# A change to a kernel

A Trainium2 kernel in Tile for eight cores. Each change is traced through the code before it is run; then its result is given, and at the end why.

## The inputs

From the reference program:

~~~python
D_MODEL = 2048
BATCH = 1
SEQ = 256
DEPTH = 1
HEAD_DIM = 128
LRU_BLOCKS = 6
LRU_BD = 128
LRU_W = LRU_BLOCKS * LRU_BD
LRU_C = 8.0
CONV_W = 4
SWA_HEADS = 6
SWA_W = SWA_HEADS * HEAD_DIM
DILATED_PATTERNS = ((128, 1), (512, 4), (2048, 16))
SB_HEADS = 4
SB_W = SB_HEADS * HEAD_DIM
MIX_W = LRU_W + SWA_W + SB_W
IN_W = 2 * LRU_W + 3 * SWA_W + 3 * SB_W
Q_BLOCK = 128
REL_BUCKETS = 32
REL_MAX_DIST = 2048
PEER_HEADS = 8
PEER_NKEYS = 128
PEER_EXPERTS = PEER_NKEYS * PEER_NKEYS
PEER_DQ = 256
PEER_TOPK = 16
TOK_BLOCK = 128
NEG_INF = -1e30
EPS = 1e-6
kernel_name = "hybrid_lru_dilated_stickbreak_peer_block"
_drawn_inputs = setup_float32
def setup_float32(seed: int = 0) -> dict:
    key = jax.random.key(0)
    ks = jax.random.split(key, 24)
    D = D_MODEL
    f32 = jnp.float32
    def nrm(k, shape, s):
        return jax.random.normal(k, shape, f32) * s
    u = jax.random.uniform(ks[13], (DEPTH, LRU_W), f32, minval=0.9, maxval=0.999)
    sig = u ** (1.0 / LRU_C)
    lam = jnp.log(sig) - jnp.log1p(-sig)
    return {
        "x": nrm(ks[0], (BATCH, SEQ, D), 1.0),
        "c": nrm(ks[1], (BATCH, D), 1.0),
        "w_mod": nrm(ks[2], (DEPTH, D, 6 * D), 0.5 * D ** -0.5),
        "b_mod": nrm(ks[3], (DEPTH, 6 * D), 0.02),
        "norm_mix": 1.0 + nrm(ks[4], (DEPTH, D), 0.02),
        "norm_ffn": 1.0 + nrm(ks[5], (DEPTH, D), 0.02),
        "w_in": nrm(ks[6], (DEPTH, D, IN_W), D ** -0.5),
        "conv_w": nrm(ks[7], (DEPTH, CONV_W, LRU_W), CONV_W ** -0.5),
        "conv_b": nrm(ks[8], (DEPTH, LRU_W), 0.02),
        "lru_w_rec": nrm(ks[9], (DEPTH, LRU_BLOCKS, LRU_BD, LRU_BD), LRU_BD ** -0.5),
        "lru_b_rec": nrm(ks[10], (DEPTH, LRU_W), 0.02),
        "lru_w_in": nrm(ks[11], (DEPTH, LRU_BLOCKS, LRU_BD, LRU_BD), LRU_BD ** -0.5),
        "lru_b_in": nrm(ks[12], (DEPTH, LRU_W), 0.02),
        "lru_lambda": lam,
        "rel_bias": nrm(ks[14], (REL_BUCKETS, SWA_HEADS), 0.1),
        "gnorm_lru": 1.0 + nrm(ks[15], (DEPTH, LRU_W), 0.02),
        "gnorm_swa": 1.0 + nrm(ks[16], (DEPTH, SWA_W), 0.02),
        "gnorm_sb": 1.0 + nrm(ks[17], (DEPTH, SB_W), 0.02),
        "w_out": nrm(ks[18], (DEPTH, MIX_W, D), MIX_W ** -0.5),
        "peer_wq": nrm(ks[19], (DEPTH, D, PEER_HEADS * PEER_DQ), D ** -0.5),
        "peer_subkeys": nrm(ks[20], (DEPTH, PEER_HEADS, 2, PEER_NKEYS, PEER_DQ // 2), (PEER_DQ // 2) ** -0.5),
        "peer_u": nrm(ks[21], (DEPTH, PEER_EXPERTS, D), D ** -0.5),
        "peer_v": nrm(ks[22], (DEPTH, PEER_EXPERTS, D), 1.0),
        "final_norm": 1.0 + nrm(ks[23], (D,), 0.02),
    }
def setup_float32(seed=0):
    import zlib
    import numpy as np
    out = dict(_drawn_inputs(seed))
    spreads = {}
    factors = {'norm_mix': 3.73,
     'conv_b': 2.819,
     'lru_b_rec': 31.574,
     'lru_b_in': 24.613,
     'rel_bias': 3.337,
     'gnorm_lru': 96.27,
     'gnorm_swa': 99.625,
     'gnorm_sb': 124.255,
     'final_norm': 23.201,
     'norm_ffn': 18.718}
    for name, (base, spread) in spreads.items():
        noise = np.random.default_rng([zlib.crc32(name.encode()), seed]).standard_normal(out[name].shape)
        drawn = base * np.exp(spread * noise) if base else spread * noise
        out[name] = jnp.asarray(drawn.astype(out[name].dtype))
    for name, factor in factors.items():
        out[name] = (out[name] * factor).astype(out[name].dtype)
    return out
def setup_inputs():
    return {k: jnp.asarray(v).astype(jnp.bfloat16) for k, v in setup_float32(0).items()}
~~~

## The kernel

This version passes the check below. Parts that the changes do not touch are left out, as marked.

~~~python
import numpy as np
import concourse.bass as bass
from concourse import mybir
from concourse.kernels.custom_comms.mesh import (
    tile_mesh_allgather_device,
    tile_mesh_alltoall_device,
    tile_mesh_reducescatter_device,
)
AF = mybir.ActivationFunctionType
ALU = mybir.AluOpType
BF = mybir.dt.bfloat16
F32 = mybir.dt.float32
U32 = mybir.dt.uint32
AX = mybir.AxisListType.X
GROUPS = [list(range(8))]
EPS = 1e-6
SCALE = 128.0 ** -0.5
def input_shard_spec():
    ax = ("core_a", "core_b", "hbm")
    return {
        "w_out": (None, None, ax),
        "peer_wq": (None, None, ax),
        "peer_subkeys": (None, ax, None, None, None),
        "peer_u": (None, ax, None),
        "peer_v": (None, ax, None),
    }
def _bias_tables():
    dist = 255 - np.arange(512)
    d = np.maximum(dist, 0)
    large = 16 + (np.log(np.maximum(d, 1) / 16) / np.log(2048 / 16) * 16).astype(np.int32)
    large = np.minimum(large, 31)
    bucket = np.where(d < 16, d, large)
    mult = (d <= 128).astype(int) + ((d % 4 == 0) & (d <= 512)) + ((d % 16 == 0) & (d <= 2048))
    ok = (dist >= 0) & (mult > 0)
    onehot = np.zeros((32, 512), np.float32)
    onehot[bucket[ok], np.arange(512)[ok]] = 1.0
    row = np.where(ok, np.log(np.maximum(mult, 1)), -1e30).astype(np.float32)[None, :]
    return onehot, row
def kernel(tc, ins, outs):
    nc = tc.nc
    V, S, P, T = nc.vector, nc.scalar, nc.gpsimd, nc.tensor
# ... lines 42 to 50 left out
    c_iota = nc.inline_tensor(np.tile(np.arange(128, dtype=np.float32), (128, 1)), name="c_iota")
# ... lines 52 to 56 left out
    with es:
        cst = es.enter_context(tc.sbuf_pool(name="cst", bufs=1))
        ps = es.enter_context(tc.psum_pool(name="ps", bufs=1))
        dr = es.enter_context(tc.tile_pool(name="dr", bufs=1, space=bass.MemoryType.DRAM))
        def bank(name="mm", bufs=5):
            return ps.tile([128, 512], F32, name="mm", tag="mm", bufs=bufs)
        def tbank():
            return ps.tile([128, 1024], BF, name="tp", tag="tp", bufs=3)
        ident = cst.tile([128, 128], F32, name="ident")
        identb = cst.tile([128, 128], BF, name="identb")
        iota = cst.tile([128, 128], F32, name="iota")
        iotab = cst.tile([128, 128], BF, name="iotab")
        ones = cst.tile([128, 128], F32, name="ones")
        onesb = cst.tile([128, 1], BF, name="onesb")
        zeros = cst.tile([128, 256], F32, name="zeros")
        par0 = cst.tile([32, 128], BF, name="par0")
        par = cst.tile([32, 128], BF, name="par")
        pv = cst.tile([128, 64], F32, name="pv")
# ... lines 75 to 80 left out
        def SL(slot, shape, dt=BF):
            return b8p.tile(shape, dt, name=f"s{slot}", tag=f"s{slot}", bufs=1)
        def LL(slot, shape, dt=BF):
            return l8p.tile(shape, dt, name=f"l{slot}", tag=f"l{slot}", bufs=1)
        early_cm = tc.sbuf_pool(name="early", bufs=1)
        early = early_cm.__enter__()
        wz = early.tile([128, 512], BF, name="wz")
        V.memset(wz[:], 0.0)
        def rows(ap, n):
            return ap.rearrange("(r p) -> r p", p=128)
        D = nc.sync.dma_start
# ... lines 92 to 97 left out
        G_ = P.dma_start
        wrec = cst.tile([128, 128], BF, name="wrec")
        wgin = cst.tile([128, 128], BF, name="wgin")
        sbm = early.tile([128, 2, 256], F32, name="sbm")
        relb = cst.tile([32, 1], BF, name="relb")
        ohb = early.tile([32, 512], BF, name="ohb")
        mrow = early.tile([1, 512], F32, name="mrow")
        flip = cst.tile([128, 128], F32, name="flip")
        sk = cst.tile([128, 2, 128], BF, name="sk")
        xs = cst.tile([128, 2, 256], BF, name="xs")
# ... lines 108 to 121 left out
        def bulk(out, in_, depth=6, after=None, flight=flight, **kw):
            d = nc.sync.dma_start(out=out, in_=in_, **kw)
            if after is not None:
                tc.add_manual_dep(
# ... lines 126 to 129 left out
            if len(flight) >= depth:
                tc.add_manual_dep(
# ... lines 132 to 137 left out
        for tb in range(2):
            for q in range(4):
                bulk(xt[:, tb, q * 512:(q + 1) * 512], ins["x"][0, tb * 128:(tb + 1) * 128, q * 512:(q + 1) * 512])
        def load_mod(s, tl):
            w = tl([128, 16, 256])
            for kk in range(0, 16, 2):
                bulk(w[:, kk:kk + 2, :], wmod[:, kk:kk + 2, s, bass.ds(pid * 256, 256)])
            return w
# ... lines 146 to 161 left out
        wo = LL(1, [128, 16, 256])
        wov = ins["w_out"][0].rearrange("(k p) c -> p k c", p=128)
        for kk in range(0, 16, 2):
            bulk(wo[:, kk:kk + 2, :], wov[:, kk:kk + 2, :])
        wm2 = [load_mod(2, lambda sh: SL(12, sh))]
        uv = ins["peer_u"][0].rearrange("(e p) d -> p e d", p=128)
        vw = ins["peer_v"][0].rearrange("(e p) d -> p e d", p=128)
        uTs, uns, vvs = {}, {}, {}
        def load_pair(dst, slot, src, pr):
            dst[pr] = SL(slot, [128, 2, 2048])
            for e2 in range(2):
                for qq in range(4):
                    bulk(dst[pr][:, e2, qq * 512:(qq + 1) * 512], src[:, pr * 2 + e2, qq * 512:(qq + 1) * 512])
        load_pair(uns, 9, uv, 0)
        wm2 += [load_mod(3, lambda sh: SL(0, sh)), load_mod(4, lambda sh: LL(4, sh))]
        msched = tc.manual_schedule(engines={mybir.EngineType.PE, mybir.EngineType.DVE, mybir.EngineType.Activation})
        msched.__enter__()
        V.tensor_copy(identb[:], ident[:])
        pt0 = tbank()
        T.transpose(pt0[:, 0:32], par0[:], identb[0:32, 0:32])
        V.tensor_copy(pv[:, 0:32], pt0[:, 0:32])
        def col(i, n=1):
            return pv[:, i:i + n]
        csf = cst.tile([128, 16], F32, name="csf")
        cth = cst.tile([128, 16], F32, name="cth")
        cs2 = cst.tile([128, 16, 2], BF, name="cs2")
        S.activation(cth[:], col(0, 16), AF.Tanh, scale=0.5)
        V.scalar_tensor_tensor(csf[:], cth[:], 1.0, col(0, 16), ALU.add, ALU.mult)
        V.tensor_scalar(csf[:], csf[:], 0.5, None, ALU.mult)
        V.tensor_copy(cs2[:, :, 0], csf[:])
        V.tensor_tensor(cs2[:, :, 1], csf[:], cs2[:, :, 0], ALU.subtract)
        def xn_group(k2):
            b = bank()
            for kk in range(2):
                k = k2 * 2 + kk
                for tb in range(2):
                    o = b[:, kk * 256 + tb * 128:kk * 256 + (tb + 1) * 128]
                    T.matmul(o, xt[:, tb, k * 128:(k + 1) * 128], dg[:, tb, 0, :], start=True, stop=False)
                    T.matmul(o, xt[:, tb, k * 128:(k + 1) * 128], dg[:, tb, 1, :], start=False, stop=True)
            dst = xnTs[k2 // 4][:, (k2 % 4) * 2:(k2 % 4) * 2 + 2, :].rearrange("p a b -> p (a b)")
            (S.copy if k2 % 2 else V.tensor_copy)(dst, b[:])
        def mod_piece(w, ns, base, dst, between=None):
            mp = bank()
            for s in range(ns):
                if between:
                    between(s)
                for j in range(2):
                    o = (s * 2 + j) * 2
                    for k in range(16):
                        T.matmul(mp[:, o:o + 2], w[s][:, k, j * 128:(j + 1) * 128], cs2[:, k, :],
                                 start=(k == 0), stop=(k == 15))
            t = cst.tile([128, ns * 2], F32, name=f"modt{base}")
            v = mp[:, 0:ns * 4].rearrange("p (a b) -> p a b", b=2)
            V.tensor_tensor(t[:], v[:, :, 0], pv[:, base:base + ns * 2], ALU.add)
            return V.tensor_tensor(dst, v[:, :, 1], t[:], ALU.add)
        def f32t(name, shape, pool=early):
            return pool.tile(shape, F32, name=name)
        bb = bank()
        T.matmul(bb[0:1, :], relb[:], ohb[:], start=True, stop=True)
        eps_now = []
        def fetch_sqrt(late):
            z0 = cst.tile([128, 1], F32, name="z0", tag="z0", bufs=2)
            ep = cst.tile([128, 1], F32, name="ep", tag="ep", bufs=2)
            S.activation(z0[:], late, AF.Sqrt, scale=0.0)
            V.tensor_scalar(ep[:], z0[:], EPS, None, ALU.add)
            eps_now.append(ep)
        def rstd_of(ss, width, nd, name):
            t = cst.tile([128, width], F32, name=name + "v")
            r = cst.tile([128, width], F32, name=name)
            S.activation(t[:], ss, AF.Sqrt, scale=1.0 / nd, bias=eps_now[-1][:])
            V.reciprocal(r[:], t[:])
            return r
        xss = cst.tile([128, 2], F32, name="xss")
        hhi = SL(4, [128, 16, 256])
        xsq2 = hhi[:].rearrange("p a b -> p (a b)")[:, 2048:4096]
        xsq = hhi[:].rearrange("p a b -> p (a b)")[:, 0:2048]
        S.activation(xsq, xt[:, 0, :], AF.Square, accum_out=xss[:, 0:1])
        V.scalar_tensor_tensor(xsq2, xt[:, 1, :], 1.0, xt[:, 1, :], ALU.mult, ALU.mult, accum_out=xss[:, 1:2])
        xr = cst.tile([128, 2], F32, name="xr")
        V.tensor_scalar(xr[:], xss[:], 1.0 / 2048, EPS, ALU.mult, ALU.add)
        S.activation(xr[:], xr[:], AF.Sqrt)
        V.reciprocal(xr[:], xr[:])
        dgf = early.tile([128, 2, 128], F32, name="dgf")
        dg = early.tile([128, 2, 2, 128], BF, name="dg")
        for tb in range(2):
            V.tensor_scalar(dgf[:, tb, :], ident[:], xr[:, tb:tb + 1], None, ALU.mult)
            V.tensor_copy(dg[:, tb, 0, :], dgf[:, tb, :])
            V.tensor_tensor(dg[:, tb, 1, :], dgf[:, tb, :], dg[:, tb, 0, :], ALU.subtract)
        V.tensor_tensor(mrow[:], bb[0:1, :], mrow[:], ALU.add)
        bscr = dr.tile([1, 512], F32, name="bscr")
        G_(out=bscr[:], in_=mrow[:])
        Mr = f32t("Mr", [128, 2, 256])
        for tb in range(2):
# ... lines 255 to 260 left out
        G_(out=sk[:], in_=ins["peer_subkeys"][0, 0].rearrange("c k d -> k c d"))
        xnTs = [SL(2 + i, [128, 8, 256], F32) for i in range(2)]
        wb = bank()
        for _ in range(10):
            T.matmul(wb[:], wz[:, 0:128], wz[:], start=True, stop=True)
        mine = cst.tile([128, 4], F32, name="mine")
        def xn_some(s):
            for k2 in ((0, 1, 2, 3, 4) if s == 0 else (5, 6, 7)):
                xn_group(k2)
            if s == 0:
                T.transpose(pt[:, 0:32], par[:], identb[0:32, 0:32])
                V.tensor_copy(pv[:, 32:64], pt[:, 0:32])
        pt = tbank()
        got_mod = mod_piece(wm1, 2, 32, mine[:], between=xn_some)
        modall = cst.tile([128, 8, 4], F32, name="modall")
        tile_mesh_allgather_device(tc, modall[:], mine[:], "R p f -> S p R f", replica_groups=GROUPS)
        sp = cst.tile([128, 4], F32, name="sp")
        S.activation(sp[:, 0:1], col(51), AF.Softplus, scale=-1.0)
        V.tensor_scalar(sp[:, 1:2], sp[:, 0:1], -4.0, None, ALU.mult)
        V.tensor_scalar(sp[:, 2:3], sp[:, 0:1], 4.0, None, ALU.mult)
        hb = cst.tile([128, 2], F32, name="hb")
        V.tensor_scalar(hb[:], pv[:, 49:51], 0.5, None, ALU.mult)
        Acol = cst.tile([128, 8, 2], F32, name="Acol")
        Bcol = cst.tile([128, 8, 2], F32, name="Bcol")
        V.scalar_tensor_tensor(Acol[:], modall[:, :, 2:4], 1.0, col(16, 16).rearrange("p (a b) -> p a b", b=2), ALU.add, ALU.mult)
        V.tensor_copy(Bcol[:], modall[:, :, 0:2])
        hlo = SL(5, [128, 16, 256])
        Af = Acol[:].rearrange("p a b -> p (a b)")
        Bf = Bcol[:].rearrange("p a b -> p (a b)")
        def xk(k):
            return xnTs[k // 8][:, k % 8, :]
        for k in range(16):
            if k % 3 == 2:
# ... lines 294 to 296 left out
        V.tensor_copy(iotab[:], iota[:])
        def zT(w, o, lo=None):
            src = hlo if lo else hhi
            for k in range(16):
                T.matmul(o, w[:, k, :], src[:, k, :], start=(k == 0 and not lo), stop=(k == 15 and lo is not False))
        def zN(w, o, tbs=(0, 1)):
            for tb in tbs:
                for k in range(16):
                    T.matmul(o[:, tb * 128:(tb + 1) * 128], hhi[:, k, tb * 128:(tb + 1) * 128], w[:, k, :],
                             start=(k == 0), stop=(k == 15))
        ysq = early.tile([128, 4, 128], BF, name="ysq")
        yabx = cst.tile([128, 260], F32, name="yabx")
        yab = yabx[:, 0:256].bitcast(BF).rearrange("p (a f) -> p a f", a=2)
        vN = early.tile([128, 2, 2, 128], BF, name="vN")
        fA_ = [f32t(f"fA{i}", [128, 264]) for i in range(11)]
        def wt(m):
            return wzs[m // 2][:, :, m % 2, :]
# ... lines 314 to 316 left out
        with tc.If(pid < 6) as role:
# ... lines 318 to 320 left out
            xcb = early.tile([128, 256], BF, name="xcb")
            qkT = f32t("qkT", [128, 512])
            sts = [f32t(f"st{tb}", [128, 4]) for tb in range(2)]
            Pns = [early.tile([128, 256], BF, name=f"Pn{tb}") for tb in range(2)]
# ... lines 325 to 331 left out
            for k in range(16):
                hf = early.tile([128, 256], F32, name="hf", tag="hf", bufs=8)
# ... lines 334 to 336 left out
                else:
                    S.activation(hf[:], xk(k), AF.Identity, scale=Af[:, k:k + 1], bias=Bf[:, k:k + 1])
                    (V if k % 4 == 1 else P).tensor_tensor(hlo[:, k, :], hf[:], hhi[:, k, :], ALU.subtract)
            gp = bank()
            T.matmul(gp[:, 0:256], wrec[:], xcb[:], start=True, stop=True)
            T.matmul(gp[:, 256:512], wgin[:], xcb[:], start=True, stop=True)
            zT(wt(3), ga)
            zT(wt(1), z_b[:, 0:256], lo=True)
            zT(wt(2), z_k[:, 0:256], lo=True)
            S.activation(thr, gp[:, 0:256], AF.Tanh, scale=0.5, bias=hb[:, 0:1])
            S.activation(thi, gp[:, 256:512], AF.Tanh, scale=0.5, bias=hb[:, 1:2])
            S.activation(a_, thr, AF.Exp, scale=sp[:, 1:2], bias=sp[:, 1:2])
            S.activation(tl, thr, AF.Tanh, scale=sp[:, 2:3], bias=sp[:, 2:3])
            S.activation(gg, ga, AF.Square)
            V.scalar_tensor_tensor(gx, thi, 1.0, xc, ALU.add, ALU.mult)
            V.tensor_tensor(u_, a_, a_, ALU.mult)
            V.scalar_tensor_tensor(u_, u_, 1.0, tl, ALU.add, ALU.mult)
            V.tensor_scalar(gg, gg, 0.044715, 1.0, ALU.mult, ALU.add)
            V.tensor_tensor(gg, ga, gg, ALU.mult)
            S.activation(qkT[:, 0:256], z_b[:, 0:256], AF.Copy, scale=SCALE)
            S.activation(gg, gg, AF.Tanh, scale=0.7978845608028654)
            S.activation(u_, u_, AF.Sqrt)
            V.tensor_copy(qkT[:, 256:512], z_k[:, 0:256])
            z_v = bank()
            zN(wt(4), z_v[:, 0:256], tbs=(0,))
            lbs = []
            for tb in range(2):
                n = (tb + 1) * 128
                lb = bank()
                T.matmul(lb[:, 0:n], flip[:], Mr[:, tb, 0:n], start=True, stop=False)
                T.matmul(lb[:, 0:n], qkT[:, tb * 128:(tb + 1) * 128], qkT[:, 256:256 + n], start=False, stop=True)
                lbs.append(lb)
            V.scalar_tensor_tensor(u_, u_, 0.5, gx, ALU.mult, ALU.mult)
            for tb in range(2):
                n = (tb + 1) * 128
                st = sts[tb]
                V.reduce_max(st[:, 0:1], lbs[tb][:, 0:n], AX)
                V.tensor_scalar(st[:, 1:2], st[:, 0:1], -1.0, None, ALU.mult)
            for tb in range(2):
                n = (tb + 1) * 128
                L, st = fA_[8 + tb], sts[tb]
                S.activation(L[:, 0:n], lbs[tb][:, 0:n], AF.Exp, bias=st[:, 1:2], accum_out=st[:, 2:3])
            V.scalar_tensor_tensor(gg, gg, 1.0, ga, ALU.add, ALU.mult)
            for tb in range(2):
                n = (tb + 1) * 128
# ... lines 382 to 385 left out
            pT = early.tile([128, 384], BF, name="pT", tag="pT", bufs=2)
            zN(wt(4), z_v[:, 0:256], tbs=(1,))
            for i3, (tb, s2) in enumerate(((0, 0), (1, 0), (1, 1))):
                T.transpose(tpb[:, i3 * 128:(i3 + 1) * 128], Pns[tb][:, s2 * 128:(s2 + 1) * 128], identb[:])
            V.tensor_copy(pT[:], tpb[:, 0:384])
            S.copy(vN[:, 0, :, :].rearrange("p b c -> p (b c)"), z_v[:, 0:256])
            V.tensor_tensor_scan(xc, a_, u_, 0.0, ALU.mult, ALU.add)
            V.scalar_tensor_tensor(gx, xc, 0.5, gg, ALU.mult, ALU.mult)
            S.activation(ysq[:, 0:2, :].rearrange("p a b -> p (a b)"), gx, AF.Square)
            ybp = bank()
            for i3, (tb, s2) in enumerate(((0, 0), (1, 0), (1, 1))):
                T.matmul(ybp[:, tb * 128:(tb + 1) * 128], vN[:, 0, s2, :], pT[:, i3 * 128:(i3 + 1) * 128], start=(s2 == 0), stop=(s2 == tb))
            V.tensor_scalar(yab[:, 0, :], gx, col(52), None, ALU.mult)
            V.tensor_scalar(yab[:, 1, :], ybp[:, 0:256], col(53), None, ALU.mult)
            S.activation(ysq[:, 2:4, :].rearrange("p a b -> p (a b)"), ybp[:, 0:256], AF.Square)
        with role.Else():
            zq = [bank() for _ in range(2)]
            zk = [bank() for _ in range(2)]
            qc = f32t("qkT", [128, 512])
            kc = f32t("kc", [128, 512])
            def wb_(m):
                return wzb[m // 2][:, :, m % 2, :]
            Abs = {}
            lofs = (0, 128)
            def sb_scores(i):
                lc = bank()
                for tb in range(2):
                    n = (tb + 1) * 128
                    T.matmul(lc[:, lofs[tb]:lofs[tb] + n], qc[:, i * 256 + tb * 128:i * 256 + (tb + 1) * 128], kc[:, i * 256:i * 256 + n], start=True, stop=True)
                for tb in range(2):
                    n = (tb + 1) * 128
                    om, cp = fA_[2 * (2 * i + tb)], fA_[2 * (2 * i + tb) + 1]
                    S.activation(om[:, 0:n], lc[:, lofs[tb]:lofs[tb] + n], AF.Tanh, scale=0.5 * SCALE)
                    V.tensor_scalar(om[:, 0:n], om[:, 0:n], -0.5, 0.5, ALU.mult, ALU.add)
                    V.tensor_tensor(om[:, 0:n], om[:, 0:n], sbm[:, tb, 0:n], ALU.max)
                    P.memset(cp[:, n:n + 1], 1.0)
                    V.tensor_tensor_scan(cp[:, 0:n][:, ::-1], om[:, 0:n][:, ::-1], zeros[:, 0:n], 1.0, ALU.mult, ALU.add)
                    Ab = early.tile([128, 256], BF, name=f"Ab{i}{tb}")
                    V.tensor_tensor(Ab[:, 0:n], cp[:, 1:n + 1], cp[:, 0:n], ALU.subtract)
                    Abs[i, tb] = Ab
            pTs = {}
            def probs_T(i):
                tpb = tbank()
                for i3, (tb, s2) in enumerate(((0, 0), (1, 0), (1, 1))):
                    T.transpose(tpb[:, i3 * 128:(i3 + 1) * 128], Abs[i, tb][:, s2 * 128:(s2 + 1) * 128], identb[:])
                pTs[i] = early.tile([128, 384], BF, name="pT", tag="pT", bufs=2)
                V.tensor_copy(pTs[i][:], tpb[:, 0:384])
            def sb_out(i):
                ycp = bank()
                for i3, (tb, s2) in enumerate(((0, 0), (1, 0), (1, 1))):
                    T.matmul(ycp[:, tb * 128:(tb + 1) * 128], vN[:, i, s2, :], pTs[i][:, i3 * 128:(i3 + 1) * 128], start=(s2 == 0), stop=(s2 == tb))
                S.activation(ysq[:, 2 * i:2 * i + 2, :].rearrange("p a b -> p (a b)"), ycp[:, 0:256], AF.Square)
                V.tensor_scalar(yab[:, i, :], ycp[:, 0:256], col(59 + i), None, ALU.mult)
            for i in range(2):
                zT(wb_(i), zq[i][:, 0:256])
                S.copy(qc[:, i * 256:(i + 1) * 256], zq[i][:, 0:256])
                zT(wb_(2 + i), zk[i][:, 0:256])
                (S.copy if i == 0 else V.tensor_copy)(kc[:, i * 256:(i + 1) * 256], zk[i][:, 0:256])
                if i == 0:
                    z2 = bank()
                sb_scores(i)
            zN(wb_(4), z2[:, 0:256])
# ... lines 448 to 456 left out
        msched.__enter__()
        sp_ = bank()
        for i in range(4):
            T.matmul(sp_[:, i:i + 1], ysq[:, i, :], onesb[:], start=True, stop=True)
        V.tensor_copy(yabx[:, 256:260], sp_[:, 0:4])
        yabx_all = LL(3, [128, 8, 260], F32)
        yaball = yabx_all[:, :, 0:256].bitcast(BF).rearrange("p r (a f) -> p r a f", a=2)
        tile_mesh_allgather_device(tc, yabx_all[:], yabx[:], "R p f -> S p R f", replica_groups=GROUPS)
        def u_transpose(e, shared=True, by=None):
            if e % 2 == 0:
                uTs[e // 2] = SL((1, 2, 3, 4, 5, 0, 11, 8)[e // 2], [128, 2, 16, 128])
            un = uns[e // 2][:, e % 2, :]
            for half in range(2):
                tpb = tbank()
                for kk in range(8):
                    k = half * 8 + kk
                    T.transpose(tpb[:, kk * 128:(kk + 1) * 128], un[:, k * 128:(k + 1) * 128], identb[:])
                dst = uTs[e // 2][:, e % 2, half * 8:(half + 1) * 8, :].rearrange("p a b -> p (a b)")
                (by or (V.tensor_copy if half == 0 and shared else S.copy))(dst, tpb[:])
            if e in (1, 3):
                load_pair(uns, 9 + e // 2, uv, 6 + e // 2)
        fetch_sqrt(yabx[:, 256:257])
        mine2 = cst.tile([128, 6], F32, name="mine2")
        u_transpose(0, by=V.tensor_copy)
        mod_piece(wm2[:1], 1, 36, mine2[:, 0:2])
        def row_bcast(*cs, evac=True):
            b = bank()
            n = 256 * len(cs)
            ds = []
            for i, c2 in enumerate(cs):
                for j in range(2):
                    d = cst.tile([128, 128], F32, name="dgt", tag="dgt", bufs=4)
                    V.tensor_scalar(d[:], ident[:], c2[:, j:j + 1], None, ALU.mult)
                    ds.append(d)
            for i, d in enumerate(ds):
                T.matmul(b[:, i * 128:(i + 1) * 128], ones[:], d[:], start=True, stop=True)
            row = cst.tile([128, n], F32, name="row", tag=f"row{n}", bufs=2)
            if evac:
                S.copy(row[:], b[:, 0:n])
                return row
            return lambda: (S.copy(row[:], b[:, 0:n]), row[:])[1]
        for pr in range(1, 3):
            load_pair(uns, 9 + pr, uv, pr)
        wq = LL(2, [128, 16, 256])
        wqv = ins["peer_wq"][0].rearrange("(k p) c -> p k c", p=128)
        for kk in range(0, 16, 2):
            bulk(wq[:, kk:kk + 2, :], wqv[:, kk:kk + 2, :])
        for pr in range(3, 6):
            load_pair(uns, 11 - pr, uv, pr)
        wm3 = [load_mod(5, lambda sh: SL(12, sh))]
        late0 = cst
        yss_in = yabx_all[:, :, 256:260]
        gs = cst.tile([128, 3, 2], F32, name="gs")
        V.reduce_sum(gs[:, 0:2, :].rearrange("p a t -> p (a t)"), yss_in[:, 0:6, :].rearrange("p r f -> p f r"), AX)
        V.reduce_sum(gs[:, 2, :], yss_in[:, 6:8, :].rearrange("p r (a t) -> p t r a", t=2), mybir.AxisListType.XY)
        V.tensor_scalar(gs[:, 2, :], gs[:, 2, :], 768.0 / 512.0, None, ALU.mult)
        gr = rstd_of(gs[:].rearrange("p a b -> p (a b)"), 6, 768, "gr")
        x1 = cst.tile([128, 2, 256], F32, name="x1")
        x1s = cst.tile([128, 2], F32, name="x1s")
        ob_c = bank()
        obs = []
        for tb in range(2):
            ob = bank()
            for r in range(6):
                T.matmul(ob[:, 0:256], yaball[:, r, 0, tb * 128:(tb + 1) * 128], wo[:, r, :], start=(r == 0), stop=(r == 5))
            for r in range(6):
                T.matmul(ob[:, 256:512], yaball[:, r, 1, tb * 128:(tb + 1) * 128], wo[:, 6 + r, :], start=(r == 0), stop=(r == 5))
            for h in range(4):
                T.matmul(ob_c[:, tb * 256:(tb + 1) * 256], yaball[:, 6 + h // 2, h % 2, tb * 128:(tb + 1) * 128], wo[:, 12 + h, :], start=(h == 0), stop=(h == 3))
            obs.append(ob)
        g1r = row_bcast(mine2[:, 0:2], evac=False)
        mxs = [late0.tile([128, 256], F32, name=f"mx{tb}") for tb in range(2)]
        for tb in range(2):
            S.activation(mxs[tb][:], obs[tb][:, 0:256], AF.Copy, scale=gr[:, tb:tb + 1])
        g1b = g1r()
        for tb in range(2):
            mx, ob = mxs[tb], obs[tb]
            V.scalar_tensor_tensor(mx[:], ob[:, 256:512], gr[:, 2 + tb:3 + tb], mx[:], ALU.mult, ALU.add)
            V.scalar_tensor_tensor(mx[:], ob_c[:, tb * 256:(tb + 1) * 256], gr[:, 4 + tb:5 + tb], mx[:], ALU.mult, ALU.add)
        for tb in range(2):
            mx, E = mxs[tb], (P, V)[tb]
            E.tensor_tensor(mx[:], mx[:], g1b, ALU.mult)
            E.tensor_tensor(x1[:, tb, :], mx[:], xs[:, tb, :], ALU.add)
        mod_piece(wm2[1:3], 2, 38, mine2[:, 2:6])
        for tb in range(2):
            S.activation(mxs[tb][:], x1[:, tb, :], AF.Square, accum_out=x1s[:, tb:tb + 1])
        u_transpose(1, shared=False)
        A2c = cst.tile([128, 2], F32, name="A2c")
        V.scalar_tensor_tensor(A2c[:], mine2[:, 4:6], 1.0, col(44, 2), ALU.add, ALU.mult)
        A2b = row_bcast(A2c[:])[:]
        x1sall = cst.tile([128, 8, 2], F32, name="x1sall")
        tile_mesh_allgather_device(tc, x1sall[:], x1s[:], "R p f -> S p R f", replica_groups=GROUPS)
        for tb in range(2):
            V.tensor_tensor(mxs[tb][:], x1[:, tb, :], A2b, ALU.mult)
        x1t = cst.tile([128, 2], F32, name="x1t")
        V.reduce_sum(x1t[:], x1sall[:].rearrange("p r f -> p f r"), AX)
        x1r = rstd_of(x1t[:], 2, 2048, "x1r")
        h2T = late0.tile([128, 2, 256], BF, name="h2T")
        wb2 = bank()
        for _ in range(6):
            T.matmul(wb2[:], identb[:], wo[:, 0:2, :].rearrange("p a b -> p (a b)"), start=True, stop=True)
        hps = [bank() for _ in range(2)]
        for tb in range(2):
            d = cst.tile([128, 128], F32, name="dgt", tag="dgt", bufs=4)
            V.tensor_scalar(d[:], ident[:], x1r[:, tb:tb + 1], None, ALU.mult)
            for j in range(2):
                T.matmul(hps[j][:, tb * 128:(tb + 1) * 128], mxs[tb][:, j * 128:(j + 1) * 128], d[:], start=True, stop=True)
        S.activation(h2T[:, 0, :], hps[0][:, 0:256], AF.Identity, bias=mine2[:, 2:3])
        V.tensor_scalar(h2T[:, 1, :], hps[1][:, 0:256], mine2[:, 3:4], None, ALU.add)
        h2all = LL(4, [128, 8, 2, 256])
        tile_mesh_allgather_device(tc, h2all[:], h2T[:], "R p a f -> S p R a f", replica_groups=GROUPS)
        early_cm.__exit__(None, None, None)
        for e in range(2, 7):
            u_transpose(e)
        h2k = h2all[:].rearrange("p r a f -> p (r a) f")
        actg = LL(0, [128, 16, 256])
        act_ps = {}
        def expert_act(e):
            if e % 2 == 0:
                act_ps[0] = bank()
            ap_ = act_ps[0]
            for k in range(16):
                T.matmul(ap_[:, (e % 2) * 256:(e % 2 + 1) * 256], uTs[e // 2][:, e % 2, k, :], h2k[:, k, :], start=(k == 0), stop=(k == 15))
            if e % 2:
                S.activation(actg[:, e - 1:e + 1, :].rearrange("p a b -> p (a b)"), ap_[:], AF.Gelu_apprx_tanh)
        rt = es.enter_context(tc.sbuf_pool(name="rt", bufs=1))
        skT = rt.tile([128, 2, 128], F32, name="skT")
        tps = tbank()
        for cc in range(2):
            T.transpose(tps[:, cc * 128:(cc + 1) * 128], sk[:, cc, :], identb[:])
        V.tensor_copy(skT[:].rearrange("p a b -> p (a b)"), tps[:, 0:256])
        qp = bank()
        for cc in range(2):
            for k in range(16):
                T.matmul(qp[:, cc * 256:(cc + 1) * 256], wq[:, k, cc * 128:(cc + 1) * 128], h2k[:, k, :], start=(k == 0), stop=(k == 15))
        qT = rt.tile([128, 2, 256], F32, name="qT")
        V.tensor_copy(qT[:].rearrange("p a b -> p (a b)"), qp[:])
        u_transpose(7, shared=False)
        scp = bank()
        for tb in range(2):
            for cc in range(2):
                i = tb * 2 + cc
                T.matmul(scp[:, i * 128:(i + 1) * 128], qT[:, cc, tb * 128:(tb + 1) * 128], skT[:, cc, :], start=True, stop=True)
        sc = rt.tile([128, 4, 128], F32, name="sc")
        V.tensor_copy(sc[:].rearrange("p a b -> p (a b)"), scp[:])
        def step(e):
            if e + 8 < 16:
                u_transpose(e + 8, shared=False)
            expert_act(e)
            for pr, slot in {4: [(1, 7)], 5: [(2, 6)], 7: [(3, 9), (5, 1)], 9: [(4, 10), (6, 2), (7, 3), (0, 4)]}.get(e, []):
                load_pair(vvs, slot, vw, pr)
        for e in range(4):
            step(e)
        v16 = rt.tile([128, 4, 16], F32, name="v16")
        i16 = rt.tile([128, 4, 16], U32, name="i16")
        i16f = rt.tile([128, 4, 16], F32, name="i16f")
        for i in range(4):
            s2 = rt.tile([128, 128], F32, name="s2", tag="s2", bufs=2)
# ... lines 615 to 620 left out
        cand = rt.tile([128, 2, 256], F32, name="cand")
        best = rt.tile([128, 2, 16], F32, name="best")
        pos = rt.tile([128, 2, 16], U32, name="pos")
        for tb in range(2):
# ... lines 625 to 627 left out
            c2 = rt.tile([128, 256], F32, name="c2", tag="c2", bufs=2)
# ... lines 629 to 633 left out
        ab = rt.tile([128, 2, 2, 16], U32, name="ab")
        abf = rt.tile([128, 2, 2, 16], F32, name="abf")
# ... lines 636 to 638 left out
        nb = rt.tile([128, 2, 2], F32, name="nb")
        lst = rt.tile([128, 3, 2, 16], BF, name="lst")
        ge = rt.tile([128, 2, 16], F32, name="ge")
        V.tensor_scalar(nb[:, 0, :], best[:, :, 0], -1.0, None, ALU.mult)
        for tb in range(2):
            S.activation(ge[:, tb, :], best[:, tb, :], AF.Exp, bias=nb[:, 0, tb:tb + 1], accum_out=nb[:, 1, tb:tb + 1])
        for cc in range(2):
            for tb in range(2):
                ohg = rt.tile([128, 16, 16], F32, name="ohg", tag="ohg", bufs=2)
# ... lines 648 to 650 left out
                with nc.allow_low_precision("indices below 128 are exact"):
                    V.reduce_sum(lst[:, cc, tb, :], ohg[:], AX)
        rz = rt.tile([128, 2], F32, name="rz")
        V.reciprocal(rz[:], nb[:, 1, :])
        for tb in range(2):
# ... lines 656 to 659 left out
        for s in range(3):
            for tb in range(2):
                T.transpose(lp[0:16, s * 256 + tb * 128:s * 256 + (tb + 1) * 128], lst[:, s, tb, :], identb[:])
        step(6)
        lT = rt.tile([16, 3, 256], BF, name="lT")
        V.tensor_copy(lT[:].rearrange("p a b -> p (a b)"), lp[0:16, 0:768])
        lr = rt.tile([128, 3, 32], BF, name="lr")
        tile_mesh_alltoall_device(tc, lr[:], lT[:], "R k s (S t) -> S (R k) s t", replica_groups=GROUPS)
        lrf = rt.tile([128, 3, 32], F32, name="lrf")
        V.tensor_copy(lrf[:], lr[:])
        gsd = LL(1, [128, 8, 16, 32])
        for t in range(32):
            if t % 4 == 0:
                gb = bank()
                oh2 = rt.tile([128, 4, 128], BF, name="oh2", tag="oh2", bufs=3)
                P.tensor_tensor(oh2[:], iotab[:].unsqueeze(1).to_broadcast([128, 4, 128]),
                                lr[:, 1, t:t + 4].unsqueeze(2).to_broadcast([128, 4, 128]), ALU.subtract)
                V.tensor_scalar(oh2[:], oh2[:], 0.0, None, ALU.is_equal)
                gh1 = rt.tile([128, 4, 128], BF, name="gh1", tag="gh1", bufs=3)
            V.tensor_scalar(gh1[:, t % 4, :], iotab[:], lrf[:, 0, t:t + 1], lrf[:, 2, t:t + 1], ALU.is_equal, ALU.mult)
            T.matmul(gb[:, (t % 4) * 128:(t % 4 + 1) * 128], oh2[:, t % 4, :], gh1[:, t % 4, :], start=True, stop=True)
            if t % 4 == 3:
                S.copy(
# ... lines 683 to 686 left out
        grc = LL(2, [128, 8, 16, 32])
        tile_mesh_alltoall_device(tc, grc[:], gsd[:], "R p S i t -> S p R i t", replica_groups=GROUPS)
        def weigh(e):
            V.tensor_tensor(actg[:, e, :].rearrange("p (r t) -> p r t", t=32), actg[:, e, :].rearrange("p (r t) -> p r t", t=32),
                            grc[:, :, e, :], ALU.mult)
        for e in range(11, 16):
            step(e)
        for e in range(16):
            weigh(e)
        fetch_sqrt(actg[:, 15, 0:1])
        ypart = LL(3, [128, 2, 2048])
        oall = LL(4, [128, 2, 8, 256])
        fss = rt.tile([128, 3], F32, name="fss")
        ov = outs[0][0].rearrange("(t p) (r d) -> p t r d", p=128, r=8)
        def vcols(e, h, q):
            return vvs[e // 2][:, e % 2, :].rearrange("p (s h c) -> p h s c", h=2, c=128)[:, h, q * 4:(q + 1) * 4, :]
        def exchange(src, width, name):
            got = rt.tile([128, 8, width], BF, name=name)
            tile_mesh_alltoall_device(tc, got[:], src, "R p S d -> S p R d", replica_groups=GROUPS)
            return got
        def add_partials(got, tb, lo, width, i):
            b = bank()
            for r in range(8):
                T.matmul(b[:, 0:width], identb[:], got[:, r, :], start=(r == 0), stop=(r == 7))
            t = rt.tile([128, 256], F32, name="ft", tag="ft", bufs=2)
            xo = x1[:, tb, lo:lo + width]
            V.tensor_tensor(t[:, 0:width], b[:, 0:width], g2b[:, lo:lo + width], ALU.mult)
            V.tensor_tensor(xo, xo, t[:, 0:width], ALU.add)
            V.scalar_tensor_tensor(t[:, 0:width], xo, 1.0, xo, ALU.mult, ALU.mult, accum_out=fss[:, i:i + 1])
        def finish_block(tb, fs):
            fall = rt.tile([128, 8, 1], F32, name=f"fall{tb}")
            tile_mesh_allgather_device(tc, fall[:], fs, "R p f -> S p R f", replica_groups=GROUPS)
            ftt = rt.tile([128, 1], F32, name=f"ftt{tb}")
            V.reduce_sum(ftt[:], fall[:].rearrange("p r f -> p f r"), AX)
            fr = rstd_of(ftt[:], 1, 2048, f"fr{tb}")
            ofin = rt.tile([128, 256], BF, name=f"ofin{tb}")
            V.scalar_tensor_tensor(ofin[:], x1[:, tb, :], fr[:], fnb, ALU.mult, ALU.mult)
            tile_mesh_allgather_device(tc, oall[:, tb, :, :], ofin[:], "R p d -> S p R d", replica_groups=GROUPS)
            nc.sync.dma_start(out=ov[:, tb, :, :], in_=oall[:, tb, :, :])
        ybs = [bank() for _ in range(4)]
        for e in range(16):
            if e == 8:
                mine3 = cst.tile([128, 2], F32, name="mine3")
                mod_piece(wm3, 1, 42, mine3[:])
            if e == 11:
                row2 = row_bcast(mine3[:], col(46, 2))
                g2b, fnb = row2[:, 0:256], row2[:, 256:512]
            for q in range(4):
                T.matmul(ybs[q][:], actg[:, e, 0:128], vcols(e, q // 2, q % 2), start=(e == 0), stop=(e == 15))
        yp0 = ypart[:, 0, :].rearrange("p (s h c) -> p h s c", h=2, c=128)
        for q in range(4):
            S.copy(yp0[:, q // 2, (q % 2) * 4:(q % 2) * 4 + 4, :], ybs[q][:].rearrange("p (s c) -> p s c", c=128))
        got0 = exchange(ypart[:, 0, :].rearrange("p (s d) -> p s d", s=8), 256, "got0")
        yp1 = ypart[:, 1, :].rearrange("p (h s c) -> p h s c", h=2, c=128)
        for q in range(4):
            b = bank()
            for e in range(16):
                T.matmul(b[:], actg[:, e, 128:256], vcols(e, q // 2, q % 2), start=(e == 0), stop=(e == 15))
            S.copy(ypart[:, 1, q * 512:(q + 1) * 512], b[:])
            if q == 0:
                add_partials(got0, 0, 0, 256, 0)
                finish_block(0, fss[:, 0:1])
            if q == 1:
                got1 = exchange(yp1[:, 0], 128, "got1")
            if q == 2:
                add_partials(got1, 1, 0, 128, 1)
        got2 = exchange(yp1[:, 1], 128, "got2")
        add_partials(got2, 1, 128, 128, 2)
        V.tensor_tensor(fss[:, 1:2], fss[:, 1:2], fss[:, 2:3], ALU.add)
        finish_block(1, fss[:, 1:2])
        msched.__exit__(None, None, None)
~~~

## The check

Each version is built for the chip and then run in the instruction-level simulator with its race detector on. The run must end, and the outputs must be finite and agree with the reference within bounds. A version can fail by a data race, a semaphore race, a deadlock, NaN or inf, wrong values, a read of memory that it has not written, or a refusal by the build. The simulator fills memory that was never written with NaN and refuses most reads of bytes that still belong to an earlier tile. Tile gives a tile its slot at its first write; tiles of one tag take their slots in the order in which the code first writes them, while other ready work may be reordered; a deadlock over slots is found when the kernel is built.

## Change 1, to the kernel above

~~~diff
--- before.py
+++ after.py
@@ -225,10 +225,12 @@
             S.activation(z0[:], late, AF.Sqrt, scale=0.0)
             V.tensor_scalar(ep[:], z0[:], EPS, None, ALU.add)
             eps_now.append(ep)
-        def rstd_of(ss, width, nd, name):
+        def rstd_of(ss, width, nd, name, between=None):
             t = cst.tile([128, width], F32, name=name + "v")
             r = cst.tile([128, width], F32, name=name)
             S.activation(t[:], ss, AF.Sqrt, scale=1.0 / nd, bias=eps_now[-1][:])
+            if between:
+                between()
             V.reciprocal(r[:], t[:])
             return r
         xss = cst.tile([128, 2], F32, name="xss")
@@ -396,8 +398,8 @@
             for i3, (tb, s2) in enumerate(((0, 0), (1, 0), (1, 1))):
                 T.matmul(ybp[:, tb * 128:(tb + 1) * 128], vN[:, 0, s2, :], pT[:, i3 * 128:(i3 + 1) * 128], start=(s2 == 0), stop=(s2 == tb))
             V.tensor_scalar(yab[:, 0, :], gx, col(52), None, ALU.mult)
+            S.activation(ysq[:, 2:4, :].rearrange("p a b -> p (a b)"), ybp[:, 0:256], AF.Square)
             V.tensor_scalar(yab[:, 1, :], ybp[:, 0:256], col(53), None, ALU.mult)
-            S.activation(ysq[:, 2:4, :].rearrange("p a b -> p (a b)"), ybp[:, 0:256], AF.Square)
         with role.Else():
             zq = [bank() for _ in range(2)]
             zk = [bank() for _ in range(2)]
@@ -511,6 +513,11 @@
         V.reduce_sum(gs[:, 2, :], yss_in[:, 6:8, :].rearrange("p r (a t) -> p t r a", t=2), mybir.AxisListType.XY)
         V.tensor_scalar(gs[:, 2, :], gs[:, 2, :], 768.0 / 512.0, None, ALU.mult)
         gr = rstd_of(gs[:].rearrange("p a b -> p (a b)"), 6, 768, "gr")
+        def keep_warm(n):
+            wb = bank()
+            for _ in range(n):
+                T.matmul(wb[:], identb[:], wo[:, 0:2, :].rearrange("p a b -> p (a b)"), start=True, stop=True)
+        keep_warm(5)
         x1 = cst.tile([128, 2, 256], F32, name="x1")
         x1s = cst.tile([128, 2], F32, name="x1s")
         ob_c = bank()
@@ -533,28 +540,27 @@
             mx, ob = mxs[tb], obs[tb]
             V.scalar_tensor_tensor(mx[:], ob[:, 256:512], gr[:, 2 + tb:3 + tb], mx[:], ALU.mult, ALU.add)
             V.scalar_tensor_tensor(mx[:], ob_c[:, tb * 256:(tb + 1) * 256], gr[:, 4 + tb:5 + tb], mx[:], ALU.mult, ALU.add)
+        u_transpose(1, shared=False)
         for tb in range(2):
             mx, E = mxs[tb], (P, V)[tb]
             E.tensor_tensor(mx[:], mx[:], g1b, ALU.mult)
             E.tensor_tensor(x1[:, tb, :], mx[:], xs[:, tb, :], ALU.add)
+        for tb in range(2):
+            S.activation(mxs[tb][:], x1[:, tb, :], AF.Square, accum_out=x1s[:, tb:tb + 1])
         mod_piece(wm2[1:3], 2, 38, mine2[:, 2:6])
-        for tb in range(2):
-            S.activation(mxs[tb][:], x1[:, tb, :], AF.Square, accum_out=x1s[:, tb:tb + 1])
-        u_transpose(1, shared=False)
         A2c = cst.tile([128, 2], F32, name="A2c")
         V.scalar_tensor_tensor(A2c[:], mine2[:, 4:6], 1.0, col(44, 2), ALU.add, ALU.mult)
         A2b = row_bcast(A2c[:])[:]
         x1sall = cst.tile([128, 8, 2], F32, name="x1sall")
         tile_mesh_allgather_device(tc, x1sall[:], x1s[:], "R p f -> S p R f", replica_groups=GROUPS)
-        for tb in range(2):
-            V.tensor_tensor(mxs[tb][:], x1[:, tb, :], A2b, ALU.mult)
+        def scale_x1():
+            for tb in range(2):
+                V.tensor_tensor(mxs[tb][:], x1[:, tb, :], A2b, ALU.mult)
         x1t = cst.tile([128, 2], F32, name="x1t")
         V.reduce_sum(x1t[:], x1sall[:].rearrange("p r f -> p f r"), AX)
-        x1r = rstd_of(x1t[:], 2, 2048, "x1r")
+        x1r = rstd_of(x1t[:], 2, 2048, "x1r", between=scale_x1)
         h2T = late0.tile([128, 2, 256], BF, name="h2T")
-        wb2 = bank()
-        for _ in range(6):
-            T.matmul(wb2[:], identb[:], wo[:, 0:2, :].rearrange("p a b -> p (a b)"), start=True, stop=True)
+        keep_warm(5)
         hps = [bank() for _ in range(2)]
         for tb in range(2):
             d = cst.tile([128, 128], F32, name="dgt", tag="dgt", bufs=4)
@@ -696,7 +702,9 @@
         fetch_sqrt(actg[:, 15, 0:1])
         ypart = LL(3, [128, 2, 2048])
         oall = LL(4, [128, 2, 8, 256])
-        fss = rt.tile([128, 3], F32, name="fss")
+        fss = rt.tile([128, 2], F32, name="fss")
+        pay = [rt.tile([128, 258], BF, name=f"pay{tb}") for tb in range(2)]
+        gall = [SL((0, 5)[tb], [128, 8, 258]) for tb in range(2)]
         ov = outs[0][0].rearrange("(t p) (r d) -> p t r d", p=128, r=8)
         def vcols(e, h, q):
             return vvs[e // 2][:, e % 2, :].rearrange("p (s h c) -> p h s c", h=2, c=128)[:, h, q * 4:(q + 1) * 4, :]
@@ -704,7 +712,7 @@
             got = rt.tile([128, 8, width], BF, name=name)
             tile_mesh_alltoall_device(tc, got[:], src, "R p S d -> S p R d", replica_groups=GROUPS)
             return got
-        def add_partials(got, tb, lo, width, i):
+        def add_partials(got, tb, lo, width, ss, last=False):
             b = bank()
             for r in range(8):
                 T.matmul(b[:, 0:width], identb[:], got[:, r, :], start=(r == 0), stop=(r == 7))
@@ -712,17 +720,22 @@
             xo = x1[:, tb, lo:lo + width]
             V.tensor_tensor(t[:, 0:width], b[:, 0:width], g2b[:, lo:lo + width], ALU.mult)
             V.tensor_tensor(xo, xo, t[:, 0:width], ALU.add)
-            V.scalar_tensor_tensor(t[:, 0:width], xo, 1.0, xo, ALU.mult, ALU.mult, accum_out=fss[:, i:i + 1])
-        def finish_block(tb, fs):
-            fall = rt.tile([128, 8, 1], F32, name=f"fall{tb}")
-            tile_mesh_allgather_device(tc, fall[:], fs, "R p f -> S p R f", replica_groups=GROUPS)
+            if last:
+                S.activation(t[:, 0:width], xo, AF.Square, accum_out=ss)
+            else:
+                V.scalar_tensor_tensor(t[:, 0:width], xo, 1.0, xo, ALU.mult, ALU.mult, accum_out=ss)
+            V.tensor_tensor(pay[tb][:, lo:lo + width], xo, fnb[:, lo:lo + width], ALU.mult)
+        def finish_block(tb):
+            tile_mesh_allgather_device(tc, gall[tb][:], pay[tb][:], "R p f -> S p R f", replica_groups=GROUPS)
             ftt = rt.tile([128, 1], F32, name=f"ftt{tb}")
-            V.reduce_sum(ftt[:], fall[:].rearrange("p r f -> p f r"), AX)
+            V.reduce_sum(ftt[:], gall[tb][:, :, 256:258].bitcast(F32).rearrange("p r f -> p f r"), AX)
             fr = rstd_of(ftt[:], 1, 2048, f"fr{tb}")
-            ofin = rt.tile([128, 256], BF, name=f"ofin{tb}")
-            V.scalar_tensor_tensor(ofin[:], x1[:, tb, :], fr[:], fnb, ALU.mult, ALU.mult)
-            tile_mesh_allgather_device(tc, oall[:, tb, :, :], ofin[:], "R p d -> S p R d", replica_groups=GROUPS)
-            nc.sync.dma_start(out=ov[:, tb, :, :], in_=oall[:, tb, :, :])
+            for hf_ in range(2):
+                sl = slice(hf_ * 4, hf_ * 4 + 4)
+                V.tensor_scalar(oall[:, tb, sl, :], gall[tb][:, sl, 0:256], fr[:], None, ALU.mult)
+                nc.sync.dma_start(out=ov[:, tb, sl, :], in_=oall[:, tb, sl, :])
+        def ss_slot(tb):
+            return pay[tb][:, 256:258].bitcast(F32)
         ybs = [bank() for _ in range(4)]
         for e in range(16):
             if e == 8:
@@ -744,14 +757,14 @@
                 T.matmul(b[:], actg[:, e, 128:256], vcols(e, q // 2, q % 2), start=(e == 0), stop=(e == 15))
             S.copy(ypart[:, 1, q * 512:(q + 1) * 512], b[:])
             if q == 0:
-                add_partials(got0, 0, 0, 256, 0)
-                finish_block(0, fss[:, 0:1])
+                add_partials(got0, 0, 0, 256, ss_slot(0))
+                finish_block(0)
             if q == 1:
                 got1 = exchange(yp1[:, 0], 128, "got1")
             if q == 2:
-                add_partials(got1, 1, 0, 128, 1)
+                add_partials(got1, 1, 0, 128, fss[:, 0:1])
         got2 = exchange(yp1[:, 1], 128, "got2")
-        add_partials(got2, 1, 128, 128, 2)
-        V.tensor_tensor(fss[:, 1:2], fss[:, 1:2], fss[:, 2:3], ALU.add)
-        finish_block(1, fss[:, 1:2])
+        add_partials(got2, 1, 128, 128, fss[:, 1:2], last=True)
+        V.tensor_tensor(ss_slot(1), fss[:, 0:1], fss[:, 1:2], ALU.add)
+        finish_block(1)
         msched.__exit__(None, None, None)
~~~

### Trace

1. The diff, hunk by hunk.
- `rstd_of` gains `between`, called between the Sqrt on `S` and the reciprocal on `V`.
- In the `If` branch, the Square of `ybp[:, 0:256]` into `ysq[:, 2:4]` moves ahead of the `V.tensor_scalar` that reads the same bank.
- `keep_warm(n)` takes one "mm" bank (bufs=5) and issues n matmuls of `identb` by `wo[:, 0:2]`. There is a new call after `gr`, and a second call replaces `wb2`.
- `u_transpose(1)` moves up before the `x1` arithmetic, and the two Squares move before `mod_piece(wm2[1:3], ...)`.
- The `mxs` scaling becomes `scale_x1`, passed as `between`.
- `fss` shrinks to two columns. `pay` (two `[128, 258]` BF tiles) and `gall` (tags s0 and s5) are new.
- `add_partials` writes `pay`, and its last call squares on `S`.
- `finish_block` makes one gather, writes `oall` on `V`, and issues two output DMAs.

2. `ybp`: after the swap, is there a same-bank collision between ACT and DVE? Both instructions only read. The Trainium skill's PSUM page says even two reads of one bank by two engines collide, but Tile serializes any same-bank pair of two engines within a tensor. The outputs `ysq` and `yab` are different tiles, so only the order of the two readers changes.

3. First `keep_warm(5)`: can the banks deadlock? The first writes follow in the order `sp_`, `mp` (36), `wb`, `ob_c`, `ob0`, `ob1`, the `row_bcast` bank, then `mp` (38).
- `sp_` is released after `V.tensor_copy(yabx[:, 256:260], ...)`, and mp(36) after the two adds into `mine2`. Both are written before the call.
- At the row_bcast bank the live ones are `ob_c`, two `ob` and that bank, with `wb` already released by its own fifth matmul, since nothing reads it. That is at most five.
- mp(38) needs a slot and has one from `wb`, without needing the `mx` arithmetic to end.

The matmul is `identb` [128,128] by 512 bf16 columns, one bank of fp32. Each has start=True, so no old bits matter. `wo` is loaded by eight bulks before this and read later by the `ob` matmuls; its slot's next tile is `gsd`, far below. Closed.

4. `u_transpose(1, shared=False)` moved: does the order of slots or loads change? For e=1, `e % 2` is 1, so no new uTs tile is made; it uses `uTs[0]`, created by `u_transpose(0)`. It ends with `load_pair(uns, 9, uv, 6)`. Slot 9 held `uns[0]`, whose readers are u_transpose(0) and this one. Between the old and the new place stand `mod_piece`, the Squares and the `x1` arithmetic, none of which calls `bulk`. The order of bulk loads is therefore unchanged, whatever the left-out dependency lines of `bulk` do.
Engines: PE does the transposes after the `row_bcast` matmuls. `S` does two copies after `S.copy(row...)` and before the Squares. None of these waits on anything later on its queue.

5. Squares before `mod_piece`: they write `mxs[tb]` as scrap, after the P or V add that reads `mxs[tb]`. The write-after-read is on the same tile, so Tile orders it. `x1s` columns 0 and 1 are both written before the gather reads `x1s[:]`.

6. `scale_x1`: does it overwrite anything read late, or run before A2b exists? `V` order is `reduce_sum(x1t)`, two multiplies, then `reciprocal`. `A2b` was made by `row_bcast(A2c[:])[:]` before the gather, and `S.copy(row...)` precedes the Sqrt on `S`. The multiplies read `x1` and write `mxs`, whose next readers are the `hps` matmuls, written after `rstd_of`. No engine waits on its own later work.

7. Second `keep_warm(5)`: same bank count as the old `wb2`, one matmul fewer. Then `hps` takes two. Closed by the loop itself.

8. `gall`: who else uses s0 and s5? `uTs` slots are (1,2,3,4,5,0,11,8), so s5 is `uTs[4]` (experts 8, 9) and s0 is `uTs[5]` (experts 10, 11). Their last readers are `expert_act(9)` and `expert_act(11)`, the latter in the loop `for e in range(11, 16)`, all before the `weigh` calls. `vvs` loads go to 7, 6, 9, 1, 10, 2, 3, 4, so neither slot is taken by a pair still being read. Size: 8·258·2 = 4128 bytes, against 2·16·128·2 = 8192 for the uTs tile in that slot. `l8p` tags are separate.

9. Space in `rt`, in 32-byte units: removed are two `fall` (32) and two `ofin` (512), 1088 bytes. Added are two `pay`, 516 padded to 544, 1088 bytes. `fss` stays in one unit. Growth is zero.

10. `pay` coverage. Block 0: `add_partials(got0, 0, 0, 256, ss_slot(0))` writes columns 0:256, and the sum goes through `accum_out` to 256:258. Block 1: 0:128 at q==2, 128:256 in the last call, and `ss_slot(1)` from `fss[:, 0:1] + fss[:, 1:2]`, both written before. All 258 columns are written before each gather. `fnb` is bound at e == 11, before the q loop.

11. Alignment and view of the fp32 sum: byte 512 of each 516-byte row, and in `gall` r·516 + 512, all multiples of 4. `[:, :, 256:258].bitcast(F32)` gives [128, 8, 1] with a row step of 129 words. Rearranged to `p f r`, the reduction over 8 gives [128, 1], fp32 out, so no low-precision check arises.

12. Does the fp32 sum survive travel as bf16? Source and destination of the gather are both BF, so no cast occurs and DMA moves bytes. The low half of an fp32 may look like a bf16 NaN if read as one number. Compute readers of `gall` use 0:256 as BF and 256:258 as F32 only, so no arithmetic sees that pattern. Whether a finiteness test looks at DMA data by dtype is not shown; it remains a risk, not a finding.

13. Values: out = bf16(bf16(x1·fnb)·fr), where earlier it was one rounding of x1·fr·fnb. The order of factors is immaterial; one more bf16 rounding adds about 2^-9 relative error, small beside the bf16 partials. The final sums use Square on `S` in fp32, as `x1s` does. `fr` is a [128,1] fp32 pointer scalar; operands are SBUF on `V`.

14. Output: halves `slice(0,4)` and `slice(4,8)` cover r = 0..7. `ov[:, tb, sl, :]` is [128,4,256], matching `oall[:, tb, sl, :]`. `oall` takes l4 after `h2all`, last read by `expert_act(15)`. Each DMA follows its own `tensor_scalar`. On `S`, block 0's Sqrt waits for the gather before the copies of q = 1, as it did for `fall`; that gather needs only work already issued, so peers advance alike.

15. Weighing: slots, banks, coverage, alignment and order all close. The riskiest new access is the fp32 sum inside the BF tile `pay`, closed by `gall[tb][:, :, 256:258].bitcast(F32)` reading it back whole; a finiteness check of the raw gather is the leftover doubt. A pass is expected.

Verdict before the run: it passes the check (chance of passing: 77 in 100).

### Result

The version produced NaN or inf.

~~~text
concourse.bass_interp.WorkerFailure: Worker process crashed during simulation: 1 (exit code 1), 2 (exit code 1)
Worker 1 raised bass_rust.NonfiniteError: pay0_2303 has 1 nan elements, 0.0030281007751937986%
(The other workers' errors are in this exception's `raised`, and on stderr.)
~~~

## Trying a fix

Step 12 raised this as a risk: worker 1's one NaN in `pay0_2303`, 0.00302810% of 128·258 elements, fits an fp32 half read as bf16. The repair declares `pay` and `gall` F32 and views the data as BF, like `yabx`; fp32 built from finite bf16 pairs stays finite.

~~~diff
--- before.py
+++ after.py
@@ -704,6 +704,6 @@
         oall = LL(4, [128, 2, 8, 256])
         fss = rt.tile([128, 2], F32, name="fss")
-        pay = [rt.tile([128, 258], BF, name=f"pay{tb}") for tb in range(2)]
-        gall = [SL((0, 5)[tb], [128, 8, 258]) for tb in range(2)]
+        pay = [rt.tile([128, 129], F32, name=f"pay{tb}") for tb in range(2)]
+        gall = [SL((0, 5)[tb], [128, 8, 129], F32) for tb in range(2)]
         ov = outs[0][0].rearrange("(t p) (r d) -> p t r d", p=128, r=8)
         def vcols(e, h, q):
@@ -725,16 +725,18 @@
             else:
                 V.scalar_tensor_tensor(t[:, 0:width], xo, 1.0, xo, ALU.mult, ALU.mult, accum_out=ss)
-            V.tensor_tensor(pay[tb][:, lo:lo + width], xo, fnb[:, lo:lo + width], ALU.mult)
+            pb = pay[tb][:, 0:128].bitcast(BF)
+            V.tensor_tensor(pb[:, lo:lo + width], xo, fnb[:, lo:lo + width], ALU.mult)
         def finish_block(tb):
             tile_mesh_allgather_device(tc, gall[tb][:], pay[tb][:], "R p f -> S p R f", replica_groups=GROUPS)
             ftt = rt.tile([128, 1], F32, name=f"ftt{tb}")
-            V.reduce_sum(ftt[:], gall[tb][:, :, 256:258].bitcast(F32).rearrange("p r f -> p f r"), AX)
+            V.reduce_sum(ftt[:], gall[tb][:, :, 128:129].rearrange("p r f -> p f r"), AX)
+            gb16 = gall[tb][:, :, 0:128].bitcast(BF)
             fr = rstd_of(ftt[:], 1, 2048, f"fr{tb}")
             for hf_ in range(2):
                 sl = slice(hf_ * 4, hf_ * 4 + 4)
-                V.tensor_scalar(oall[:, tb, sl, :], gall[tb][:, sl, 0:256], fr[:], None, ALU.mult)
+                V.tensor_scalar(oall[:, tb, sl, :], gb16[:, sl, :], fr[:], None, ALU.mult)
                 nc.sync.dma_start(out=ov[:, tb, sl, :], in_=oall[:, tb, sl, :])
         def ss_slot(tb):
-            return pay[tb][:, 256:258].bitcast(F32)
+            return pay[tb][:, 128:129]
         ybs = [bank() for _ in range(4)]
         for e in range(16):
~~~

The sum is now a real F32 column, and each other F32 word takes sign and exponent from a finite bf16, so neither view shows a NaN. Each row keeps its 516 bytes, so space and slots do not grow, and both gather operands stay of one dtype. New are the sliced BF views, built as `yab` and `yaball` are. What remains is a race or bound that the early stop hid, which the trace's slot and rounding counts make unlikely. Chance of passing: 86 in 100.

The patched version passed the check.

The run confirms that F32 tiles with BF views pass the simulator's check; nothing ran on a chip. The patch only quiets the check: the same bytes travel in the same 516-byte rows. It adds no order and gives up no part of the change. No other printed place holds an fp32 sum in a BF tile. The other hunks passed together, so none is proven alone.

## Why change 1 failed

Where the simulator checks an operand that is read, it judges it in the dtype of the view through which it is read; the message names the tile but not the access that tripped it, likely the gather, which reads `pay[tb][:]` with no bitcast and so as BF. Before the change the sums travelled from `fss` to `fall` as F32 and the outputs from `ofin` as BF, so each dtype had its own gather.

On a chip only the checker objects: the gather has BF at both ends and casts nothing, and the code sums those columns as F32 (not run).

The trace in hindsight. Step 12 reached the right bytes and then left them, because a finiteness test of DMA data by dtype "is not shown". It gave that doubt little weight, although the check lists "NaN or inf" as a failure beside "wrong values", and the gather's own operand `pay[tb][:]` presents all 258 columns as BF.

It also made no count. A low half is NaN as bf16 when its eight exponent bits are all ones and its seven mantissa bits are not all zero: 254 of 65,536 patterns. If the low halves are taken as evenly spread, 128 sums per tile give about half a NaN, and the 2,048 sums of eight cores and two blocks about eight. A clean run under such a test is very unlikely, so the chance of 77 rested on there being no such test. Step 15 then calls the access closed because it is read back whole, which says nothing about that test.

The kernel prints the safe direction: `yabx` is F32, holds its sums in `yabx[:, 256:260]`, and carries bf16 through `yabx[:, 0:256].bitcast(BF)`. Comparing `pay` with it would have shown the reversal. Step 11 settled only alignment and shape. Its sizes, and the slot, bank and padding counts of steps 3, 8 and 9, hold on recount. Step 3's order is wrong in one place: the loop first writes the `ob` of tb = 0 and only then `ob_c`; no bank count changes by it. Step 13 says that the final sums use Square on `S`; only the call with `last=True` does, while the other two are still squared on `V` by `V.scalar_tensor_tensor`. The run of the patched version showed no second fault.

To carry over. When a change packs fp32 values into a bf16 tile through a bitcast and sends the whole tile through a bf16 view, check the low halves as bf16 numbers and count how many values are exposed to the simulator's NaN check. Carrying finite bf16 pairs in an F32 tile, as `yabx` does, avoids false NaNs.
